# A change to a kernel

A Trainium2 kernel in Tile for eight cores. Each change is traced through the code before it is run; then its result is given, and at the end why.

## The inputs

From the reference program:

~~~python
D_MODEL = 1024
BATCH = 1
SEQ = 1024
DEPTH = 1
HEAD_DIM = 64
NA_HEADS = 8
NA_WIDTH = NA_HEADS * HEAD_DIM
NA_KR_MAX = 8
NA_KC = 16
GRID_W = 64
WG_HEADS = 8
WG_KV_HEADS = 2
WG_WIDTH = WG_HEADS * HEAD_DIM
WG_KV_WIDTH = WG_KV_HEADS * HEAD_DIM
WINDOW = 128
WG_BLOCK = 128
N_EXPERTS = 16
EC_CAPACITY_FACTOR = 2
D_FF = 2048
IN_SPLITS = (NA_WIDTH, NA_WIDTH, NA_WIDTH, WG_WIDTH, WG_KV_WIDTH, WG_KV_WIDTH, D_MODEL, D_MODEL)
IN_WIDTH = sum(IN_SPLITS)
LN_EPS = 1e-5
DN_ALPHA = (2 * DEPTH) ** 0.25
DN_BETA = (8 * DEPTH) ** -0.25
NEG_INF = -1e30
kernel_name = "hybrid_natten_wgqa_ecmoe_deepnorm"
_drawn_inputs = setup_float32
def setup_float32(seed: int = 0) -> dict:
    key = jax.random.key(0)
    ks = jax.random.split(key, 17)
    f = jnp.float32
    nrm = lambda k, shape, s: jax.random.normal(k, shape, f) * s
    L = DEPTH
    return {
        "x": nrm(ks[0], (BATCH, SEQ, D_MODEL), 1.0),
        "w_in": nrm(ks[1], (L, D_MODEL, IN_WIDTH), D_MODEL ** -0.5),
        "b_in": nrm(ks[2], (L, IN_WIDTH), 0.01),
        "rpb": nrm(ks[3], (L, NA_HEADS, 2 * NA_KR_MAX - 1, 2 * NA_KC - 1), 0.02),
        "sink": nrm(ks[4], (L, WG_HEADS), 0.5),
        "w_branch_a": nrm(ks[5], (L, NA_WIDTH, D_MODEL), DN_BETA * NA_WIDTH ** -0.5),
        "w_branch_b": nrm(ks[6], (L, WG_WIDTH, D_MODEL), DN_BETA * WG_WIDTH ** -0.5),
        "w_out": nrm(ks[7], (L, D_MODEL, D_MODEL), DN_BETA * D_MODEL ** -0.5),
        "ln1_g": 1.0 + nrm(ks[8], (L, D_MODEL), 0.02),
        "ln1_b": nrm(ks[9], (L, D_MODEL), 0.01),
        "w_router": nrm(ks[10], (L, D_MODEL, N_EXPERTS), D_MODEL ** -0.5),
        "w_gate": nrm(ks[11], (L, N_EXPERTS, D_MODEL, D_FF), D_MODEL ** -0.5),
        "w_up": nrm(ks[12], (L, N_EXPERTS, D_MODEL, D_FF), D_MODEL ** -0.5),
        "w_down": nrm(ks[13], (L, N_EXPERTS, D_FF, D_MODEL), DN_BETA * D_FF ** -0.5),
        "ln2_g": 1.0 + nrm(ks[14], (L, D_MODEL), 0.02),
        "ln2_b": nrm(ks[15], (L, D_MODEL), 0.01),
    }
def setup_float32(seed=0):
    import zlib
    import numpy as np
    out = dict(_drawn_inputs(seed))
    spreads = {}
    factors = {'b_in': 8.0,
     'rpb': 43.795,
     'sink': 8.0,
     'ln1_g': 2.751,
     'ln1_b': 5.488,
     'ln2_g': 8.262,
     'ln2_b': 16.474}
    for name, (base, spread) in spreads.items():
        noise = np.random.default_rng([zlib.crc32(name.encode()), seed]).standard_normal(out[name].shape)
        drawn = base * np.exp(spread * noise) if base else spread * noise
        out[name] = __import__('jax').numpy.asarray(drawn.astype(out[name].dtype))
    for name, factor in factors.items():
        out[name] = (out[name] * factor).astype(out[name].dtype)
    return out
def setup_inputs():
    return {k: jnp.asarray(v).astype(jnp.bfloat16) for k, v in setup_float32(0).items()}
~~~

## The kernel

This version passes the check below. Lines that stand in the diff are not repeated here, as marked.

~~~python
import numpy as np
import ml_dtypes
from concourse import mybir
import concourse.bass as bass
from concourse.kernels.custom_comms import mesh
BF = mybir.dt.bfloat16
F32 = mybir.dt.float32
I32 = mybir.dt.int32
Op = mybir.AluOpType
Act = mybir.ActivationFunctionType
X = mybir.AxisListType.X
G8 = [list(range(8))]
NEG = -1e30
ALPHA = 2.0 ** 0.25
KS = [0, 8, 24, 32]
def input_shard_spec():
    A = ("core_a", "core_b", "hbm")
    return {
        "w_gate": (None, A, None, None),
        "w_up": (None, A, None, None),
        "w_down": (None, A, None, None),
# ... lines 22 to 42 stand in the diff
    d = np.abs(s - q).astype(np.float32)
    out = np.zeros((8, 128, 384), np.float32)
    for h in range(8):
        out[h] = np.where(d <= 128, -(2.0 ** -(h + 1)) * d, NEG)
    return out
# ... lines 48 to 56 stand in the diff
    c_idx = nc.inline_tensor((1023 - tok).astype(np.int32).reshape(128, 16), name="c_idx")
# ... lines 58 to 64 stand in the diff
    def close(cm):
        cm.__exit__(None, None, None)
    psum_cm = tc.psum_pool(name="ps", bufs=1)
    ps = psum_cm.__enter__()
    def mm_tile(shape=(128, 512), dt=F32, name="mm"):
        return ps.tile(list(shape), dt, name=name, tag="mm", bufs=4)
    def tr_tile(shape=(128, 1024), dt=BF, name="tr"):
        return ps.tile(list(shape), dt, name=name, tag="tr", bufs=2)
    def acc_tile(shape=(128, 512), dt=F32, name="acc"):
        return ps.tile(list(shape), dt, name=name, tag="acc", bufs=2)
    flip = [0]
    def evac(o, i):
        flip[0] ^= 1
        if flip[0]:
# ... lines 79 to 148 stand in the diff
    for e in range(2):
        for j in range(4):
            for n in ("w_gate", "w_up"):
                pieces.append((e, n, j, ins[n][0, e].rearrange("(k p) f -> p k f", p=128)[:, :, 512 * j:512 * (j + 1)]))
        for j in range(4):
            pieces.append((e, "w_down", j, ins["w_down"][0, e].rearrange("(c p) f -> p c f", p=128)[:, 4 * j:4 * (j + 1), :]))
    W = {}
    def load_piece(i, pool, tag):
        e, n, j, src = pieces[i]
        shp = [128, 8, 512] if n != "w_down" else [128, 4, 1024]
        wt = pool.tile(shp, BF, name=f"w{i}", tag=tag)
        h = shp[1] // 2
# ... lines 161 to 276 stand in the diff
        load_piece(i, R2, f"s{i}")
    mixT = B.tile([128, 8, 128], BF, name="mixT")
    for c4 in range(2):
        pa, pb = mm_tile(), mm_tile()
        for c in range(4):
            cc = c4 * 4 + c
            for h in range(8):
                nc.tensor.matmul(pa[:, c * 128:(c + 1) * 128], wab[0:64, h, cc * 128:(cc + 1) * 128], rec[0:64, h, :],
# ... lines 285 to 324 stand in the diff
    nm = B.tile([128, 1], F32, name="nm")
    nc.vector.tensor_reduce(nm[:], pl[:, 0:16], X, Op.max, negate=True)
    aff = B.tile([128, 16], F32, name="aff")
    rsum = B.tile([128, 1], F32, name="rsum")
    nc.scalar.activation(aff[:], pl[:, 0:16], Act.Exp, bias=nm[:], scale=1.0, accum_out=rsum[:])
    rinv = B.tile([128, 1], F32, name="rinv")
    nc.vector.reciprocal(rinv[:], rsum[:])
    nc.vector.tensor_scalar(aff[:], aff[:], rinv[:], None, Op.mult)
    af = P.tile([128, 8, 2], F32, name="af")
    mesh.tile_mesh_alltoall_device(tc, af[:], aff[:].rearrange("p (s f) -> p s f", s=8), replica_groups=G8)
    close(cmB)
    cmL, L = open_pool(name="late", side="right", bufs=1, reuse_waits="tile")
    xall = L.tile([128, 8, 1024], BF, name="xall")
    mesh.tile_mesh_allgather_device(tc, xall[:], x1b[:], "R p f -> S p R f", replica_groups=G8)
    aff16 = af[:].rearrange("p a b -> p (a b)")
    key = P.tile([128, 16], F32, name="key")
    nc.vector.tensor_scalar(key[:], aff16, 1e-30, None, Op.add)
    ki = key[:].bitcast(I32)
    nc.vector.tensor_scalar(ki, ki, -1024, None, Op.bitwise_and)
    nc.vector.tensor_tensor(ki, ki, idx[:], Op.bitwise_or)
    def split3(src, nm):
        a3 = P.tile([128, 3, 16], BF, name=f"a3{nm}")
        r1 = P.tile([128, 16], F32, name=f"r1{nm}")
        r2 = P.tile([128, 16], F32, name=f"r2{nm}")
        nc.vector.tensor_copy(a3[:, 0, :], src)
        nc.vector.tensor_tensor(r1[:], src, a3[:, 0, :], Op.subtract)
        nc.vector.tensor_copy(a3[:, 1, :], r1[:])
        nc.vector.tensor_tensor(r2[:], r1[:], a3[:, 1, :], Op.subtract)
        nc.vector.tensor_copy(a3[:, 2, :], r2[:])
        return a3
    k3 = split3(key[:], "k")
    pt = tr_tile()
# ... lines 357 to 362 stand in the diff
            pm = mm_tile()
            for q in range(4):
                i = (hf * 4 + q) * 2 + e
# ... lines 366 to 388 stand in the diff
                kk = k4 * 4 + k
                for j in range(8):
                    nc.tensor.matmul(pm[:, k * 128:(k + 1) * 128], xall[:, j, kk * 128:(kk + 1) * 128], oh[:, j, e, :],
# ... lines 392 to 399 stand in the diff
            nc.tensor.matmul(pg[:, 0:3], oh[:, j, e, :], g3[:, :, 2 * j + e], start=(j == 0), stop=(j == 7))
        nc.vector.tensor_reduce(gate[:, e:e + 1], pg[:, 0:3], X, Op.add)
        pt = tr_tile()
# ... lines 403 to 409 stand in the diff
    ohA = M.tile([128, 8, 2, 128], BF, name="ohA")
    mesh.tile_mesh_alltoall_device(tc, ohA[:].rearrange("p r e f -> p r (e f)"), ohT[:].rearrange("p r e f -> p r (e f)"),
                                   replica_groups=G8)
# ... lines 413 to 420 stand in the diff
            pg, pu = mm_tile(), mm_tile()
            wg_, wu_ = W[(e, "w_gate", j)], W[(e, "w_up", j)]
            for c in range(4):
                for k in range(8):
                    nc.tensor.matmul(pg[:, c * 128:(c + 1) * 128], wg_[:, k, c * 128:(c + 1) * 128], xinT[:, k, e, :],
                                     start=(k == 0), stop=(k == 7))
            for c in range(4):
                for k in range(8):
                    nc.tensor.matmul(pu[:, c * 128:(c + 1) * 128], wu_[:, k, c * 128:(c + 1) * 128], xinT[:, k, e, :],
                                     start=(k == 0), stop=(k == 7))
            tg = M.tile([128, 512], BF, name="tg", tag="tg", bufs=2)
# ... lines 432 to 459 stand in the diff
~~~

## The check

Each version is built for the chip and then run in the instruction-level simulator with its race detector on. The run must end, and the outputs must be finite and agree with the reference within bounds. A version can fail by a data race, a semaphore race, a deadlock, NaN or inf, wrong values, a read of memory that it has not written, or a refusal by the build. The simulator fills memory that was never written with NaN and refuses most reads of bytes that still belong to an earlier tile. Tile gives a tile its slot at its first write; tiles of one tag take their slots in the order in which the code first writes them, while other ready work may be reordered; a deadlock over slots is found when the kernel is built.

## Change 1, to the kernel above

~~~diff
--- before.py
+++ after.py
@@ -22,21 +22,23 @@
     }
 def _bf(a):
     return np.ascontiguousarray(a).astype(ml_dtypes.bfloat16)
-def _na_mask():
-    m = np.full((128, 8, 12, 32), NEG, np.float32)
-    for h in range(2):
-        for w in range(4):
-            for rr in range(8):
-                for cc in range(16):
-                    r = 8 * h + 7 - rr
-                    c = 16 * w + 15 - cc
-                    r0 = min(max(r - 4, 0), 8)
-                    c0 = min(max(c - 8, 0), 48)
-                    kr = 4 * h + np.arange(12)
-                    kc = KS[w] + np.arange(32)
-                    ok = ((kr >= r0) & (kr < r0 + 8))[:, None] & ((kc >= c0) & (kc < c0 + 16))[None]
-                    m[rr * 16 + cc, h * 4 + w][ok] = 0.0
-    return m.reshape(128, 8 * 384)
+def _na_masks():
+    row = np.full((128, 2, 12), NEG, np.float32)
+    col = np.full((128, 4, 32), NEG, np.float32)
+    for rr in range(8):
+        for cc in range(16):
+            q = rr * 16 + cc
+            for h in range(2):
+                r = 8 * h + 7 - rr
+                r0 = min(max(r - 4, 0), 8)
+                kr = 4 * h + np.arange(12)
+                row[q, h][(kr >= r0) & (kr < r0 + 8)] = 0.0
+            for w in range(4):
+                c = 16 * w + 15 - cc
+                c0 = min(max(c - 8, 0), 48)
+                kc = KS[w] + np.arange(32)
+                col[q, w][(kc >= c0) & (kc < c0 + 16)] = 0.0
+    return np.concatenate([row.reshape(128, 24), col.reshape(128, 128)], 1)
 def _wg_bias():
     q = np.arange(128)[:, None]
     s = np.arange(384)[None] - 128
@@ -48,9 +50,8 @@
 def kernel(tc, ins, outs):
     nc = tc.nc
     out = outs[0]
-    eye = np.eye(128)
-    c_ident = nc.inline_tensor(_bf(np.concatenate([eye, eye[::-1]], 1)), name="c_ident")
-    c_mask = nc.inline_tensor(_bf(_na_mask()), name="c_mask")
+    c_ident = nc.inline_tensor(_bf(np.eye(128)), name="c_ident")
+    c_mask = nc.inline_tensor(_bf(_na_masks()), name="c_mask")
     c_wgb = nc.inline_tensor(_bf(_wg_bias()), name="c_wgb")
     c_iota = nc.inline_tensor(_bf(np.tile(np.arange(128.0)[None], (128, 1))), name="c_iota")
     tok = np.arange(128)[:, None, None] + 128 * np.arange(8)[None, :, None] + np.zeros((1, 1, 2))
@@ -58,7 +59,6 @@
     sel = (np.arange(48)[:, None] % 16 == np.arange(16)[None]).astype(np.float32)
     c_sel = nc.inline_tensor(_bf(sel), name="c_sel")
     rtab_d = nc.dram_tensor("rtab", (24, 64), BF, kind="Internal")
-    pools = []
     def open_pool(**kw):
         cm = tc.sbuf_pool(**kw)
         return cm, cm.__enter__()
@@ -79,70 +79,76 @@
             nc.vector.tensor_copy(o, i)
         else:
             nc.scalar.copy(o, i)
+    fl = lambda a: a.rearrange("p a b -> p (a b)")
     cmP, P = open_pool(name="persist", bufs=1)
     cmR1, R1 = open_pool(name="ring1", bufs=1)
     cmB, B = open_pool(name="poolB", side="right", bufs=1)
     cmA, A = open_pool(name="poolA", bufs=1)
     pid = nc.sync.partition_id()
+    gpid = nc.gpsimd.partition_id()
     xv = ins["x"][0].rearrange("(t p) d -> t p d", p=128)
+    wv = ins["w_in"][0].rearrange("(k p) c -> p k c", p=128)
+    bv = ins["b_in"][0].rearrange("(c o) -> c o", o=1)
+    ident_t = P.tile([128, 128], BF, name="ident")
+    ident = ident_t[:]
+    grow = A.tile([1, 4, 1024], BF, name="grow")
+    rt = A.tile([24, 64], BF, name="rt")
+    nc.gpsimd.memset(rt[:], 0.0)
+    nc.gpsimd.dma_start(out=rt[4:19, 16:47], in_=ins["rpb"][0, bass.ds(gpid, 1)].rearrange("o i j -> (o i) j"))
+    nc.scalar.dma_start(out=ident, in_=c_ident[:, :])
+    for i, n in enumerate(["ln1_g", "ln1_b", "ln2_g", "ln2_b"]):
+        nc.scalar.dma_start(out=grow[:, i, :], in_=ins[n][0:1, :])
     xs = []
+    for t in range(8):
+        xt = A.tile([128, 1024], BF, name=f"x{t}", tag="x", bufs=7)
+        (nc.scalar if t % 2 else nc.sync).dma_start(out=xt[:], in_=xv[t])
+        xs.append(xt)
     wqk = A.tile([128, 8, 384], BF, name="wqk")
-    wv = ins["w_in"][0].rearrange("(k p) c -> p k c", p=128)
-    ident2 = P.tile([128, 256], BF, name="ident2")
-    nc.scalar.dma_start(out=ident2[:], in_=c_ident[:, :])
-    ident, jrev = ident2[:, 0:128], ident2[:, 128:256]
-    for t in range(8):
-        xt = A.tile([128, 1024], BF, name=f"x{t}")
-        (nc.sync if t % 2 else nc.scalar).dma_start(out=xt[:], in_=xv[t])
-        xs.append(xt)
+    wg = A.tile([128, 8, 256], BF, name="wg")
+    bcol = A.tile([128, 3], BF, name="bcol")
+    bgc = A.tile([128, 2], BF, name="bgc")
     kvh = pid // 4
     offs = [pid * 64, pid * 64 + 1536, pid * 64 + 512, kvh * 64 + 2048, pid * 64 + 1024, kvh * 64 + 2176]
     for i, o in enumerate(offs):
         nc.sync.dma_start(out=wqk[:, :, i * 64:(i + 1) * 64], in_=wv[:, :, bass.ds(o, 64)])
-    bcol = A.tile([128, 3], BF, name="bcol")
-    bv = ins["b_in"][0].rearrange("(c o) -> c o", o=1)
-    for i, o in enumerate(offs):
-        nc.sync.dma_start(out=bcol[64 * (i % 2):64 * (i % 2) + 64, i // 2:i // 2 + 1], in_=bv[bass.ds(o, 64), :])
-    rt = A.tile([24, 64], BF, name="rt")
-    nc.vector.memset(rt[:], 0.0)
-    nc.sync.dma_start(out=rt[4:19, 16:47], in_=ins["rpb"][0, bass.ds(pid, 1)].rearrange("o i j -> (o i) j"))
-    nc.sync.dma_start(out=rtab_d[:, :], in_=rt[:])
+    nc.gpsimd.dma_start(out=rtab_d[:, :], in_=rt[:])
     gsk = A.tile([128, 1024], BF, name="gsk")
     for r in range(8):
         src = bass.AP(rtab_d, r * 64, [[1, 16], [1, 1008]])
-        nc.sync.dma_start(out=gsk[r * 16:(r + 1) * 16, 0:1008], in_=src)
-    nmask = A.tile([128, 8, 12, 32], BF, name="nmask")
-    nc.scalar.dma_start(out=nmask[:].rearrange("p a b c -> p (a b c)"), in_=c_mask[:, :])
-    wgb = A.tile([128, 385 + 257], BF, name="wgb")
-    nc.sync.dma_start(out=wgb[:, 0:384], in_=c_wgb[bass.ds(pid, 1)].rearrange("o p k -> (o p) k"))
+        nc.gpsimd.dma_start(out=gsk[r * 16:(r + 1) * 16, 0:1008], in_=src)
+    for i, o in enumerate(offs):
+        nc.sync.dma_start(out=bcol[64 * (i % 2):64 * (i % 2) + 64, i // 2:i // 2 + 1], in_=bv[bass.ds(o, 64), :])
+    for i in range(2):
+        nc.sync.dma_start(out=bgc[:, i:i + 1], in_=bv[bass.ds(pid * 128 + 2304 + 1024 * i, 128), :])
+    nmask = A.tile([128, 152], BF, name="nmask")
+    nc.scalar.dma_start(out=nmask[:], in_=c_mask[:, :])
+    wgb = A.tile([128, 384], BF, name="wgb")
+    nc.sync.dma_start(out=wgb[:], in_=c_wgb[bass.ds(pid, 1)].rearrange("o p k -> (o p) k"))
     skc = A.tile([128, 1], BF, name="skc")
     nc.sync.dma_start(out=skc[:], in_=ins["sink"][0:1, bass.ds(pid, 1)].broadcast_to([128, 1]))
+    for i in range(2):
+        nc.sync.dma_start(out=wg[:, :, i * 128:(i + 1) * 128], in_=wv[:, :, bass.ds(pid * 128 + 2304 + 1024 * i, 128)])
     xo = B.tile([128, 1024], BF, name="xo")
     nc.sync.dma_start(out=xo[:], in_=ins["x"][0, bass.ds(pid * 128, 128), :])
-    wgt = B.tile([128, 8, 2048], BF, name="wgt")
+    wab = B.tile([128, 8, 1024], BF, name="wab")
+    for k in range(0, 8, 4):
+        nc.sync.dma_start(out=wab[0:64, k:k + 4], in_=ins["w_branch_a"][0].rearrange("(h p) d -> p h d", p=64)[:, k:k + 4])
+        nc.sync.dma_start(out=wab[64:128, k:k + 4], in_=ins["w_branch_b"][0].rearrange("(h p) d -> p h d", p=64)[:, k:k + 4])
+    wo = B.tile([128, 8, 1024], BF, name="wo")
     for k in range(0, 8, 2):
-        nc.sync.dma_start(out=wgt[:, k:k + 2, :], in_=wv[:, k:k + 2, 2304:4352])
-    wab = B.tile([128, 8, 1024], BF, name="wab")
-    nc.sync.dma_start(out=wab[0:64], in_=ins["w_branch_a"][0].rearrange("(h p) d -> p h d", p=64))
-    nc.sync.dma_start(out=wab[64:128], in_=ins["w_branch_b"][0].rearrange("(h p) d -> p h d", p=64))
-    wo = B.tile([128, 8, 1024], BF, name="wo")
-    for k in range(0, 8, 4):
-        nc.sync.dma_start(out=wo[:, k:k + 4, :], in_=ins["w_out"][0].rearrange("(k p) d -> p k d", p=128)[:, k:k + 4, :])
-    brow = B.tile([1, 2048], BF, name="brow")
-    nc.scalar.dma_start(out=brow[:], in_=ins["b_in"][0:1, 2304:4352])
+        nc.sync.dma_start(out=wo[:, k:k + 2, :], in_=ins["w_out"][0].rearrange("(k p) d -> p k d", p=128)[:, k:k + 2, :])
     wr = B.tile([128, 8, 16], BF, name="wr")
-    nc.scalar.dma_start(out=wr[:], in_=ins["w_router"][0].rearrange("(k p) e -> p k e", p=128))
-    gb = P.tile([128, 4, 1024], BF, name="gb")
-    for i, n in enumerate(["ln1_g", "ln1_b", "ln2_g", "ln2_b"]):
-        nc.scalar.dma_start(out=gb[:, i, :], in_=ins[n][0:1, :].broadcast_to([128, 1024]))
+    nc.sync.dma_start(out=wr[:], in_=ins["w_router"][0].rearrange("(k p) e -> p k e", p=128))
     iota = P.tile([128, 128], BF, name="iota")
-    nc.scalar.dma_start(out=iota[:], in_=c_iota[:, :])
+    nc.sync.dma_start(out=iota[:], in_=c_iota[:, :])
     idx = P.tile([128, 16], I32, name="idx")
-    nc.scalar.dma_start(out=idx[:], in_=c_idx[:, :])
+    nc.sync.dma_start(out=idx[:], in_=c_idx[:, :])
     sel48 = P.tile([48, 16], BF, name="sel48")
-    nc.scalar.dma_start(out=sel48[:], in_=c_sel[:, :])
+    nc.sync.dma_start(out=sel48[:], in_=c_sel[:, :])
     ones = P.tile([128, 128], BF, name="ones")
     nc.vector.memset(ones[:], 1.0)
+    mhalfc = P.tile([128, 1], BF, name="mhalfc")
+    nc.vector.memset(mhalfc[:], -0.5)
     mhalf = P.tile([128, 1], F32, name="mhalf")
     nc.vector.memset(mhalf[:], -0.5)
     pieces = []
@@ -161,116 +167,144 @@
         nc.sync.dma_start(out=wt[:, 0:h, :], in_=src[:, 0:h, :])
         nc.sync.dma_start(out=wt[:, h:, :], in_=src[:, h:, :])
         W[(e, n, j)] = wt
-    N1, N2 = 2, 9
+    N1, N2 = 4, 11
     for i in range(N1):
         load_piece(i, R1, f"s{i}")
+    gb = P.tile([128, 4, 1024], BF, name="gb")
+    for i in range(4):
+        for hf in range(2):
+            pm = mm_tile()
+            nc.tensor.matmul(pm[:], ones[0:1, :], grow[0:1, i, hf * 512:(hf + 1) * 512], start=True, stop=True)
+            evac(gb[:, i, hf * 512:(hf + 1) * 512], pm[:])
     bna = A.tile([128, 8, 12, 32], BF, name="bna")
+    g2 = A.tile([128, 2, 12, 64], BF, name="g2")
     gv = gsk[:].rearrange("p (i j) -> p i j", j=64)
-    for t in range(8):
-        h, w = t // 4, t % 4
+    for h in range(2):
         i0 = 4 * (1 - h)
-        j0 = 16 + KS[w] - 16 * w
-        nrow = 12
-        nc.gpsimd.tensor_tensor(bna[:, t], gv[:, i0:i0 + nrow, j0:j0 + 32], nmask[:, t], Op.add)
-    nc.gpsimd.tensor_copy(wgb[:, 384:385], skc[:])
-    nc.gpsimd.tensor_copy(wgb[:, 385:641], wgb[:, 0:256])
-    nc.gpsimd.tensor_copy(wgb[:, 641:642], skc[:])
+        nc.gpsimd.tensor_tensor(g2[:, h, :, 0:63], gv[:, i0:i0 + 12, 0:63],
+                                nmask[:, 12 * h:12 * h + 12].unsqueeze(2).broadcast_to([128, 12, 63]), Op.add)
+        for w in range(4):
+            j0 = 16 + KS[w] - 16 * w
+            eng = nc.gpsimd if w % 2 else nc.vector
+            eng.tensor_tensor(bna[:, 4 * h + w], g2[:, h, :, j0:j0 + 32],
+                              nmask[:, 24 + 32 * w:56 + 32 * w].unsqueeze(1).broadcast_to([128, 12, 32]), Op.add)
+    nsk = A.tile([128, 1], F32, name="nsk")
+    nc.vector.tensor_scalar(nsk[:], skc[:], -1.0, None, Op.mult)
+    SW = [A.tile([128, 385], F32, name=f"sw{i}") for i in range(3)]
+    for i in range(3):
+        nc.vector.tensor_copy(SW[i][:, 0:1], nsk[:])
     xT = A.tile([128, 8, 1024], BF, name="xT")
-    for t in range(8):
-        pt = tr_tile()
-        for k in range(8):
-            nc.tensor.transpose(pt[:, k * 128:(k + 1) * 128], xs[t][:, k * 128:(k + 1) * 128], ident)
-        evac(xT[:, :, t * 128:(t + 1) * 128], pt[:].rearrange("p (k c) -> p k c", k=8))
-    qkv = A.tile([128, 3, 1024], BF, name="qkv")
+    kT_ = A.tile([128, 1024], BF, name="kT_")
+    qwg = A.tile([128, 1024], BF, name="qwg")
+    vwT = A.tile([128, 1024], BF, name="vwT")
+    vnT = A.tile([64, 4, 16, 32], BF, name="vnT")
     qna = A.tile([64, 8, 8, 16], BF, name="qna")
+    vwg = A.tile([128, 8, 64], BF, name="vwg")
+    vna = A.tile([128, 4, 4, 64], BF, name="vna")
     for hf in range(2):
+        for t in range(4 * hf, 4 * hf + 4):
+            pt = tr_tile()
+            for k in range(8):
+                nc.tensor.transpose(pt[:, k * 128:(k + 1) * 128], xs[t][:, k * 128:(k + 1) * 128], ident)
+            evac(xT[:, :, t * 128:(t + 1) * 128], pt[:].rearrange("p (k c) -> p k c", k=8))
+        s = slice(hf * 512, (hf + 1) * 512)
         for g in range(3):
             pm = mm_tile()
             for k in range(8):
-                nc.tensor.matmul(pm[:], wqk[:, k, g * 128:(g + 1) * 128], xT[:, k, hf * 512:(hf + 1) * 512],
-                                 start=(k == 0), stop=(k == 7))
+                nc.tensor.matmul(pm[:], wqk[:, k, g * 128:(g + 1) * 128], xT[:, k, s], start=(k == 0), stop=(k == 7))
             if g == 0:
-                nc.vector.tensor_scalar(qna[:, hf * 4:hf * 4 + 4].rearrange("p w r c -> p r w c"),
-                                        pm[0:64].rearrange("p (r w c) -> p r w c", r=8, w=4),
-                                        bcol[0:64, 0:1], 0.125, Op.add, Op.mult)
-                nc.vector.tensor_scalar(qkv[64:128, 0, hf * 512:(hf + 1) * 512], pm[64:128], bcol[64:128, 0:1], 0.125,
-                                        Op.add, Op.mult)
+                for w in range(4):
+                    nc.vector.tensor_scalar(qna[:, hf * 4 + w, ::-1, ::-1],
+                                            pm[0:64].rearrange("p (r w c) -> p r w c", r=8, w=4)[:, :, w, :],
+                                            bcol[0:64, 0:1], 0.125, Op.add, Op.mult)
+                nc.vector.tensor_scalar(qwg[64:128, s], pm[64:128], bcol[64:128, 0:1], 0.125, Op.add, Op.mult)
+            elif g == 1:
+                nc.scalar.activation(kT_[:, s], pm[:], Act.Identity, bias=bcol[:, 1:2], scale=1.0)
             else:
-                nc.vector.tensor_scalar(qkv[:, g, hf * 512:(hf + 1) * 512], pm[:], bcol[:, g:g + 1], None, Op.add)
-    QT, KT, VT = qkv[:, 0, :], qkv[:, 1, :], qkv[:, 2, :]
-    vwg = A.tile([128, 8, 64], BF, name="vwg")
-    pt = tr_tile()
-    for n in range(8):
-        nc.tensor.transpose(pt[:, n * 64:(n + 1) * 64], VT[64:128, n * 128:(n + 1) * 128], ident[64:128, 64:128])
-    nc.vector.tensor_copy(vwg[:].rearrange("p a b -> p (a b)"), pt[:, 0:512])
-    vna = A.tile([128, 16, 64], BF, name="vna")
-    VTg = VT.rearrange("p (r c) -> p r c", c=64)
-    KTg = KT.rearrange("p (r c) -> p r c", c=64)
-    pt = tr_tile()
-    for g in range(4):
+                nc.vector.tensor_scalar(vwT[64:128, s], pm[64:128], bcol[64:128, 2:3], None, Op.add)
+                pv = pm[0:64].rearrange("p (r c) -> p r c", c=64)
+                for w in range(4):
+                    o_ = vnT[:, w, 8 * hf:8 * hf + 8, :]
+                    i_ = pv[:, :, KS[w]:KS[w] + 32]
+                    if w % 2:
+                        nc.scalar.activation(o_, i_, Act.Identity, bias=bcol[0:64, 2:3], scale=1.0)
+                    else:
+                        nc.vector.tensor_scalar(o_, i_, bcol[0:64, 2:3], None, Op.add)
+        pt = tr_tile()
+        for n in range(4):
+            nc.tensor.transpose(pt[:, n * 64:(n + 1) * 64], vwT[64:128, s][:, n * 128:(n + 1) * 128], ident[64:128, 64:128])
         for w in range(4):
-            c = g * 4 + w
-            vst = A.tile([64, 128], BF, name="vst", tag="vst", bufs=4)
-            nc.gpsimd.tensor_copy(vst[:].rearrange("p (a b) -> p a b", a=4), VTg[0:64, 4 * g:4 * g + 4, KS[w]:KS[w] + 32])
-            nc.tensor.transpose(pt[:, c * 64:(c + 1) * 64], vst[:], ident[0:64, 0:64])
-    nc.vector.tensor_copy(vna[:].rearrange("p a b -> p (a b)"), pt[:])
+            for g in range(2):
+                c = 4 + 2 * w + g
+                nc.tensor.transpose(pt[:, c * 64:(c + 1) * 64],
+                                    vnT[:, w, 8 * hf + 4 * g:8 * hf + 4 * g + 4, :].rearrange("p a b -> p (a b)"),
+                                    ident[0:64, 0:64])
+        nc.vector.tensor_copy(fl(vwg[:, 4 * hf:4 * hf + 4]), pt[:, 0:256])
+        nc.scalar.copy(vna[:, :, 2 * hf:2 * hf + 2, :], pt[:, 256:768].rearrange("p (w g d) -> p w g d", w=4, g=2))
+    KTg = kT_[:].rearrange("p (r c) -> p r c", c=64)
     yT = A.tile([128, 1024], BF, name="yT")
     yTg = yT[:].rearrange("p (r c) -> p r c", c=64)
-    def softmax_pv(S, ncol, nkey, vlist, po, dst):
+    def softmax_pT(S, bias, Sx, nkey, sink):
         negm = A.tile([128, 1], F32, name="negm", tag="negm", bufs=4)
-        nc.vector.tensor_reduce(negm[:], S, X, Op.max, negate=True)
+        o = 1 if sink else 0
+        nc.vector.tensor_tensor_reduce(Sx[:, o:o + nkey], S, bias, -1.0, nsk[:] if sink else 3.0e38, Op.add, Op.min, negm[:])
         pr = A.tile([128, 385], BF, name="pr", tag="pr", bufs=4)
         rs = A.tile([128, 1], F32, name="rs", tag="rs", bufs=4)
-        nc.scalar.activation(pr[:, 0:ncol], S, Act.Exp, bias=negm[:], scale=1.0, accum_out=rs[:])
+        nc.scalar.activation(pr[:, 0:o + nkey], Sx[:, 0:o + nkey], Act.Exp, bias=negm[:], scale=-1.0, accum_out=rs[:])
+        dg = A.tile([128, 128], BF, name="dg", tag="dg", bufs=4)
         ri = A.tile([128, 1], F32, name="ri", tag="ri", bufs=4)
         nc.vector.reciprocal(ri[:], rs[:])
-        nc.vector.tensor_scalar(pr[:, 0:nkey], pr[:, 0:nkey], ri[:], None, Op.mult)
-        ptt = tr_tile()
+        nc.gpsimd.tensor_scalar(dg[:], ident, ri[:], None, Op.mult)
+        ptt = mm_tile()
         for j in range(nkey // 128):
-            nc.tensor.transpose(ptt[:, j * 128:(j + 1) * 128], pr[:, j * 128:(j + 1) * 128], ident)
+            nc.tensor.matmul(ptt[:, j * 128:(j + 1) * 128], pr[:, o + j * 128:o + (j + 1) * 128], dg[:], start=True, stop=True)
         pT = A.tile([128, 384], BF, name="pT", tag="pT", bufs=4)
-        nc.scalar.copy(pT[:, 0:nkey], ptt[:, 0:nkey])
-        acc = acc_tile()
-        for j in range(nkey // 128):
-            nc.tensor.matmul(acc[po:po + 64, 0:128], vlist[j], pT[:, j * 128:(j + 1) * 128],
-                             start=(j == 0), stop=(j == nkey // 128 - 1))
-        nc.vector.tensor_copy(dst, acc[po:po + 64, 0:128] if po else acc[0:64, 0:128].rearrange("p (r c) -> p r c", c=16))
-    for t in range(8):
-        n = t
-        lo, hi = max(n - 1, 0), min(n + 1, 7)
-        nkey = (hi - lo + 1) * 128
-        S = mm_tile()
-        bs = wgb[:, 0:385] if n not in (0, 7) else (wgb[:, 128:385] if n == 0 else wgb[:, 385:642])
-        nc.tensor.matmul(S[:, 0:nkey + 1], ident, bs, start=True, stop=False)
-        nc.tensor.matmul(S[:, 0:nkey], QT[64:128, n * 128:(n + 1) * 128], KT[64:128, lo * 128:lo * 128 + nkey],
-                         start=False, stop=True)
-        softmax_pv(S[:, 0:nkey + 1], nkey + 1, nkey, [vwg[:, b, :] for b in range(lo, hi + 1)], 64,
-                   yT[64:128, n * 128:(n + 1) * 128])
-        h, w = t // 4, t % 4
-        S = mm_tile()
-        nc.tensor.matmul(S[:, 0:384], jrev, bna[:, t].rearrange("p a b -> p (a b)"), start=True, stop=False)
-        nc.tensor.matmul(S[:, 0:384].rearrange("p (a b) -> p a b", b=32), qna[:, t].rearrange("p r c -> p (r c)"),
-                         KTg[0:64, 4 * h:4 * h + 12, KS[w]:KS[w] + 32], start=False, stop=True)
-        softmax_pv(S[:, 0:384], 384, 384, [vna[:, (h + j) * 4 + w, :] for j in range(3)], 0,
-                   yTg[0:64, 8 * h:8 * h + 8, 16 * w:16 * w + 16])
+        evac(pT[:, 0:nkey], ptt[:, 0:nkey])
+        return pT
+    th = A.tile([128, 8, 2, 128], BF, name="th")
+    thR = B.tile([128, 8, 2, 128], BF, name="thR")
+    def gate_block(g, hf):
+        pm = tr_tile((128, 512), F32)
+        for k in range(8):
+            nc.tensor.matmul(pm[:], wg[:, k, g * 128:(g + 1) * 128], xT[:, k, hf * 512:(hf + 1) * 512],
+                             start=(k == 0), stop=(k == 7))
+        nc.scalar.activation(th[:, 4 * hf:4 * hf + 4, g, :], pm[:].rearrange("p (a b) -> p a b", a=4), Act.Tanh,
+                             bias=bgh[:, g:g + 1], scale=0.5)
+    bgh = A.tile([128, 2], F32, name="bgh")
+    nc.vector.tensor_scalar(bgh[:], bgc[:], 0.5, None, Op.mult)
+    for h in range(2):
+        accN, accW = acc_tile(), acc_tile()
+        for w in range(4):
+            n = 4 * h + w
+            lo, hi = max(n - 1, 0), min(n + 1, 7)
+            nkey = (hi - lo + 1) * 128
+            b0 = 128 if n == 0 else 0
+            SN, S = mm_tile(), mm_tile()
+            nc.tensor.matmul(SN[:, 0:384].rearrange("p (a b) -> p a b", b=32), qna[:, n].rearrange("p r c -> p (r c)"),
+                             KTg[0:64, 4 * h:4 * h + 12, KS[w]:KS[w] + 32], start=True, stop=True)
+            nc.tensor.matmul(S[:, 0:nkey], qwg[64:128, n * 128:(n + 1) * 128], kT_[64:128, lo * 128:lo * 128 + nkey],
+                             start=True, stop=True)
+            SNx = A.tile([128, 384], F32, name="snx", tag="snx", bufs=3)
+            pN = softmax_pT(SN[:, 0:384], bna[:, n].rearrange("p a b -> p (a b)"), SNx, 384, False)
+            pW = softmax_pT(S[:, 0:nkey], wgb[:, b0:b0 + nkey], SW[n % 3], nkey, True)
+            for j in range(3):
+                nc.tensor.matmul(accN[0:64, w * 128:(w + 1) * 128], vna[:, w, h + j, :], pN[:, j * 128:(j + 1) * 128],
+                                 start=(j == 0), stop=(j == 2))
+            for j in range(nkey // 128):
+                nc.tensor.matmul(accW[64:128, w * 128:(w + 1) * 128], vwg[:, lo + j, :], pW[:, j * 128:(j + 1) * 128],
+                                 start=(j == 0), stop=(j == nkey // 128 - 1))
+            if w % 2 == 1 and h == 0:
+                gate_block(0, w // 2)
+                gate_block(1, w // 2)
+        for w in range(4):
+            nc.vector.tensor_copy(yTg[0:64, 8 * h:8 * h + 8, 16 * w:16 * w + 16],
+                                  accN[0:64, w * 128:(w + 1) * 128].rearrange("p (r c) -> p r c", c=16)[:, ::-1, ::-1])
+        nc.scalar.copy(yT[64:128, h * 512:(h + 1) * 512], accW[64:128, :])
+        if h == 0:
+            mesh.tile_mesh_alltoall_device(tc, thR[:].rearrange("p r g f -> p r (g f)"),
+                                           th[:].rearrange("p r g f -> p r (g f)"), replica_groups=G8)
     rec = B.tile([128, 8, 128], BF, name="rec")
     mesh.tile_mesh_alltoall_device(tc, rec[:], yT[:].rearrange("p (s f) -> p s f", s=8), replica_groups=G8)
-    xoT = B.tile([128, 8, 128], BF, name="xoT")
-    pt = tr_tile()
-    for k in range(8):
-        nc.tensor.transpose(pt[:, k * 128:(k + 1) * 128], xo[:, k * 128:(k + 1) * 128], ident)
-    nc.vector.tensor_copy(xoT[:].rearrange("p a b -> p (a b)"), pt[:])
-    th = B.tile([128, 16, 128], BF, name="th")
-    for c4 in range(4):
-        pm = mm_tile()
-        for c in range(4):
-            cc = c4 * 4 + c
-            for k in range(8):
-                nc.tensor.matmul(pm[:, c * 128:(c + 1) * 128], wgt[:, k, cc * 128:(cc + 1) * 128], xoT[:, k, :],
-                                 start=(k == 0), stop=False)
-            nc.tensor.matmul(pm[:, c * 128:(c + 1) * 128], brow[0:1, cc * 128:(cc + 1) * 128], ones[0:1, :],
-                             start=False, stop=True)
-        nc.scalar.activation(th[:, c4 * 4:c4 * 4 + 4, :].rearrange("p a b -> p (a b)"), pm[:], Act.Tanh, scale=0.5)
     close(cmA)
     cmR2, R2 = open_pool(name="ring2", bufs=1, reuse_waits="tile")
     for i in range(N1, N1 + N2):
@@ -285,40 +319,43 @@
                                  start=(h == 0), stop=(h == 7))
                 nc.tensor.matmul(pb[:, c * 128:(c + 1) * 128], wab[64:128, h, cc * 128:(cc + 1) * 128], rec[64:128, h, :],
                                  start=(h == 0), stop=(h == 7))
-        ta = B.tile([128, 512], BF, name="ta", tag="ta", bufs=2)
-        tb = B.tile([128, 512], BF, name="tb", tag="tb", bufs=2)
-        fl = lambda a: a.rearrange("p a b -> p (a b)")
-        nc.vector.scalar_tensor_tensor(ta[:], fl(th[:, c4 * 4:c4 * 4 + 4, :]), 1.0, pa[:], Op.add, Op.mult)
-        nc.vector.scalar_tensor_tensor(tb[:], fl(th[:, 8 + c4 * 4:8 + c4 * 4 + 4, :]), 1.0, pb[:], Op.add, Op.mult)
-        nc.vector.tensor_tensor(fl(mixT[:, c4 * 4:c4 * 4 + 4, :]), ta[:], tb[:], Op.add)
+        ta = B.tile([128, 4, 128], BF, name="ta", tag="ta", bufs=2)
+        tb = B.tile([128, 4, 128], BF, name="tb", tag="tb", bufs=2)
+        v4 = lambda a: a[:].rearrange("p (a b) -> p a b", a=4)
+        nc.vector.scalar_tensor_tensor(ta[:], thR[:, c4 * 4:c4 * 4 + 4, 0, :], 1.0, v4(pa), Op.add, Op.mult)
+        nc.vector.scalar_tensor_tensor(tb[:], thR[:, c4 * 4:c4 * 4 + 4, 1, :], 1.0, v4(pb), Op.add, Op.mult)
+        nc.vector.tensor_tensor(mixT[:, c4 * 4:c4 * 4 + 4, :], ta[:], tb[:], Op.add)
     res = B.tile([128, 1024], F32, name="res")
-    st = B.tile([128, 2, 6], F32, name="st")
-    for hf in range(2):
+    st = B.tile([128, 4, 6], F32, name="st")
+    for hf in range(4):
+        s = slice(hf * 256, (hf + 1) * 256)
         py = acc_tile()
         for k in range(8):
-            nc.tensor.matmul(py[:], mixT[:, k, :], wo[:, k, hf * 512:(hf + 1) * 512], start=(k == 0), stop=(k == 7))
-        nc.vector.scalar_tensor_tensor(res[:, hf * 512:(hf + 1) * 512], xo[:, hf * 512:(hf + 1) * 512], 2.0 * ALPHA, py[:],
-                                       Op.mult, Op.add)
-        nc.vector.bn_stats(st[:, hf, :], res[:, hf * 512:(hf + 1) * 512])
-    def ln(pool, src, stats, eps, gi, dst, nm):
+            nc.tensor.matmul(py[:, 0:256], mixT[:, k, :], wo[:, k, s], start=(k == 0), stop=(k == 7))
+        nc.vector.scalar_tensor_tensor(res[:, s], xo[:, s], 2.0 * ALPHA, py[:, 0:256], Op.mult, Op.add)
+        nc.vector.bn_stats(st[:, hf, :], res[:, s])
+    def ln(pool, src, stats, eps, gi, dst, nm, done=None):
         mv = pool.tile([128, 2], F32, name=f"mv{nm}")
         nc.vector.bn_aggr(mv[:], stats)
         ve = pool.tile([128, 1], F32, name=f"ve{nm}")
         nc.vector.tensor_scalar(ve[:], mv[:, 1:2], eps, None, Op.add)
         rstd = pool.tile([128, 1], F32, name=f"rstd{nm}")
         nc.gpsimd.tensor_tensor(rstd[:], ve[:], mhalf[:], Op.pow)
-        for hf in range(2):
-            s = slice(hf * 512, (hf + 1) * 512)
-            nc.vector.tensor_scalar(src[:, s], src[:, s], mv[:, 0:1], rstd[:], Op.subtract, Op.mult)
-            nc.vector.tensor_tensor(src[:, s], src[:, s], gb[:, gi, s], Op.mult)
-            nc.vector.tensor_tensor(dst[:, s], src[:, s], gb[:, gi + 1, s], Op.add)
+        sl = [slice(0, 512), slice(512, 1024)]
+        for s in sl:
+            nc.vector.scalar_tensor_tensor(src[:, s], src[:, s], mv[:, 0:1], gb[:, gi, s], Op.subtract, Op.mult)
+        for i, s in enumerate(sl):
+            nc.vector.scalar_tensor_tensor(dst(i), src[:, s], rstd[:], gb[:, gi + 1, s], Op.mult, Op.add)
+            if done:
+                done(i)
     x1b = P.tile([128, 1024], BF, name="x1b")
-    ln(B, res, st[:].rearrange("p a b -> p (a b)"), 4e-5, 0, x1b, "1")
+    ln(B, res, fl(st[:]), 4e-5, 0, lambda i: x1b[:, 512 * i:512 * i + 512], "1")
     x1T = B.tile([128, 8, 128], BF, name="x1T")
     pt = tr_tile()
     for k in range(8):
         nc.tensor.transpose(pt[:, k * 128:(k + 1) * 128], x1b[:, k * 128:(k + 1) * 128], ident)
-    nc.vector.tensor_copy(x1T[:].rearrange("p a b -> p (a b)"), pt[:])
+    nc.vector.tensor_copy(fl(x1T[:, 0:4]), pt[:, 0:512])
+    nc.scalar.copy(fl(x1T[:, 4:8]), pt[:, 512:1024])
     pl = acc_tile()
     for k in range(8):
         nc.tensor.matmul(pl[:, 0:16], x1T[:, k, :], wr[:, k, :], start=(k == 0), stop=(k == 7))
@@ -357,6 +394,8 @@
     nc.tensor.transpose(pt[0:48, 0:128], k3[:].rearrange("p a b -> p (a b)"), ident)
     kT = P.tile([48, 128], BF, name="kT")
     nc.vector.tensor_copy(kT[:], pt[0:48, 0:128])
+    nkey = P.tile([128, 16], F32, name="nkey")
+    nc.vector.tensor_scalar(nkey[:], key[:], -1.0, None, Op.mult)
     krow = L.tile([128, 2, 1024], F32, name="krow")
     for e in range(2):
         for hf in range(2):
@@ -366,23 +405,35 @@
                 nc.tensor.matmul(pm[:, q * 128:(q + 1) * 128], sel48[:, i:i + 1].broadcast_to([48, 128]), kT[:],
                                  start=True, stop=True)
             evac(krow[:, e, hf * 512:(hf + 1) * 512], pm[:])
+    ACT_T, POOL_T = (2, 4, 6), (0,)
+    radj = P.tile([128, 8], F32, name="radj")
+    for t in range(8):
+        nc.gpsimd.memset(radj[:, t:t + 1], 64.0 * len(ACT_T) - (0.5 if t in ACT_T else 0.0))
     oh = P.tile([128, 8, 2, 128], BF, name="oh")
+    xinT = P.tile([128, 8, 2, 128], BF, name="xinT")
+    gate = P.tile([128, 2], F32, name="gate")
+    ghalf = P.tile([128, 2], F32, name="ghalf")
+    ohT = P.tile([128, 8, 2, 128], BF, name="ohT")
+    g3 = None
     for e in range(2):
         cs = []
         for t in range(8):
             ct = L.tile([128, 1024], BF, name=f"c{e}_{t}")
-            nc.vector.tensor_scalar(ct[:], krow[:, e, :], key[:, 2 * t + e:2 * t + e + 1], None, Op.is_lt)
+            sc = slice(2 * t + e, 2 * t + e + 1)
+            if t in ACT_T:
+                nc.scalar.activation(ct[:], krow[:, e, :], Act.Sign, bias=nkey[:, sc], scale=1.0)
+            else:
+                (nc.gpsimd if t in POOL_T else nc.vector).tensor_scalar(ct[:], krow[:, e, :], key[:, sc], None, Op.is_lt)
             cs.append(ct)
         pr = acc_tile()
         for j in range(8):
             for t in range(8):
-                nc.tensor.matmul(pr[:, j:j + 1], cs[t][:, j * 128:(j + 1) * 128], ones[:, 0:1], start=(t == 0), stop=(t == 7))
+                nc.tensor.matmul(pr[:, j:j + 1], cs[t][:, j * 128:(j + 1) * 128],
+                                 mhalfc[:] if t in ACT_T else ones[:, 0:1], start=(t == 0), stop=(t == 7))
         rank = P.tile([128, 8], F32, name=f"rank{e}")
-        nc.vector.tensor_copy(rank[:], pr[:, 0:8])
+        nc.vector.tensor_tensor(rank[:], pr[:, 0:8], radj[:], Op.add)
         for j in range(8):
             nc.vector.tensor_scalar(oh[:, j, e, :], iota[:], rank[:, j:j + 1], None, Op.is_equal)
-    xinT = P.tile([128, 8, 2, 128], BF, name="xinT")
-    for e in range(2):
         for k4 in range(2):
             pm = mm_tile()
             for k in range(4):
@@ -392,8 +443,6 @@
                                      start=(j == 0), stop=(j == 7))
             evac(xinT[:, k4 * 4:k4 * 4 + 4, e, :], pm[:].rearrange("p (a b) -> p a b", a=4))
     g3 = split3(aff16, "g")
-    gate = P.tile([128, 2], F32, name="gate")
-    ohT = P.tile([128, 8, 2, 128], BF, name="ohT")
     for e in range(2):
         pg = acc_tile()
         for j in range(8):
@@ -403,7 +452,6 @@
         for j in range(8):
             nc.tensor.transpose(pt[:, j * 128:(j + 1) * 128], oh[:, j, e, :], ident)
         nc.vector.tensor_copy(ohT[:, :, e, :], pt[:].rearrange("p (a b) -> p a b", a=8))
-    ghalf = P.tile([128, 2], F32, name="ghalf")
     nc.vector.tensor_scalar(ghalf[:], gate[:], 0.5, None, Op.mult)
     close(cmL)
     cmM, M = open_pool(name="moe", side="right", bufs=1, reuse_waits="tile")
@@ -413,8 +461,9 @@
     for i in range(N1 + N2, 24):
         s = i % (N1 + N2)
         load_piece(i, R1 if s < N1 else R2, f"s{s}")
-    oe = M.tile([128, 2, 1024], BF, name="oe")
-    oall = [M.tile([128, 8, 1024], BF, name=f"oall{e}") for e in range(2)]
+    oe = M.tile([128, 2, 2, 512], BF, name="oe")
+    oall = {}
+    pc = [None, None]
     for e in range(2):
         hT = M.tile([128, 16, 128], BF, name="hT", tag="hT", bufs=2)
         for j in range(4):
@@ -432,28 +481,34 @@
             nc.scalar.activation(tg[:], pg[:], Act.Tanh, scale=0.5)
             sg = M.tile([128, 512], BF, name="sg", tag="sg", bufs=2)
             nc.vector.scalar_tensor_tensor(sg[:], tg[:], 1.0, pg[:], Op.add, Op.mult)
-            nc.vector.tensor_tensor(hT[:, 4 * j:4 * j + 4, :].rearrange("p a b -> p (a b)"), sg[:], pu[:], Op.mult)
+            nc.vector.tensor_tensor(fl(hT[:, 4 * j:4 * j + 4, :]), sg[:], pu[:], Op.mult)
+        if e == 1:
+            for hf in range(2):
+                pc[hf] = tr_tile((128, 512), F32)
+                for r in range(8):
+                    nc.tensor.matmul(pc[hf][:], ohA[:, r, 0, :], oall[(0, hf)][:, r, :], start=(r == 0), stop=False)
         for hf in range(2):
             po = acc_tile()
             for c in range(16):
                 nc.tensor.matmul(po[:], hT[:, c, :], W[(e, "w_down", c // 4)][:, c % 4, hf * 512:(hf + 1) * 512],
                                  start=(c == 0), stop=(c == 15))
-            nc.scalar.activation(oe[:, e, hf * 512:(hf + 1) * 512], po[:], Act.Copy, scale=ghalf[:, e:e + 1])
-        mesh.tile_mesh_allgather_device(tc, oall[e][:], oe[:, e, :], "R p f -> S p R f", replica_groups=G8)
+            nc.scalar.activation(oe[:, e, hf, :], po[:], Act.Copy, scale=ghalf[:, e:e + 1])
+            oall[(e, hf)] = M.tile([128, 8, 512], BF, name=f"oall{e}{hf}", tag=f"oall{e}{hf}")
+            mesh.tile_mesh_allgather_device(tc, oall[(e, hf)][:], oe[:, e, hf, :], "R p f -> S p R f", replica_groups=G8)
     r2 = M.tile([128, 1024], F32, name="r2")
     st2 = M.tile([128, 2, 6], F32, name="st2")
     for hf in range(2):
         s = slice(hf * 512, (hf + 1) * 512)
-        pc = acc_tile()
-        for e in range(2):
-            for r in range(8):
-                nc.tensor.matmul(pc[:], ohA[:, r, e, :], oall[e][:, r, s], start=(e == 0 and r == 0), stop=(e == 1 and r == 7))
-        nc.vector.scalar_tensor_tensor(r2[:, s], x1b[:, s], ALPHA, pc[:], Op.mult, Op.add)
+        for r in range(8):
+            nc.tensor.matmul(pc[hf][:], ohA[:, r, 1, :], oall[(1, hf)][:, r, :], start=False, stop=(r == 7))
+        nc.vector.scalar_tensor_tensor(r2[:, s], x1b[:, s], ALPHA, pc[hf][:], Op.mult, Op.add)
         nc.vector.bn_stats(st2[:, hf, :], r2[:, s])
-    ob = M.tile([128, 1024], BF, name="ob")
-    ln(M, r2, st2[:].rearrange("p a b -> p (a b)"), 1e-5, 2, ob, "2")
-    fin = M.tile([128, 8, 1024], BF, name="fin")
-    mesh.tile_mesh_allgather_device(tc, fin[:], ob[:], "R p f -> S p R f", replica_groups=G8)
-    nc.scalar.dma_start(out=out[0].rearrange("(r p) d -> p r d", p=128), in_=fin[:])
+    ob = [M.tile([128, 512], BF, name=f"ob{i}") for i in range(2)]
+    ov = out[0].rearrange("(r p) d -> p r d", p=128)
+    def send(i):
+        fin = M.tile([128, 8, 512], BF, name=f"fin{i}", tag=f"oall0{i}")
+        mesh.tile_mesh_allgather_device(tc, fin[:], ob[i][:], "R p f -> S p R f", replica_groups=G8)
+        nc.scalar.dma_start(out=ov[:, :, 512 * i:512 * i + 512], in_=fin[:])
+    ln(M, r2, fl(st2[:]), 1e-5, 2, lambda i: ob[i][:], "2", send)
     for c in (cmM, cmR2, cmR1, cmP, psum_cm):
         close(c)
~~~

### Trace

1. Hunks in order.
 - The mask becomes two factors, `row` (128×24) and `col` (128×128); `nmask` is now [128,152].
 - `jrev` goes; `ident` is [128,128].
 - Loads: `x` gets a tag with 7 slots, and new tiles are `grow`, `wg`, `bgc`. The relative-bias loads move to the gpsimd queue.
 - Ring counts go from 2/9 to 4/11.
 - `gb` is built by K=1 matmuls. `bna` is built through `g2`.
 - Projections write `qna` reversed, `kT_`, `qwg`, `vwT`, `vnT`. Softmax uses `tensor_tensor_reduce` and a diagonal matmul.
 - Gates are computed sharded and exchanged into `thR`.
 - `ln` is fused; `res` is built in quarters.
 - Rank is computed partly with Sign on ScalarE and partly on GpSimd.
 - Expert outputs are gathered in halves; `pc` lives in the `tr` tag; `fin` shares the tags `oall00`/`oall01`.

2. Slots of `x`. Does x7 deadlock, being issued on the scalar queue before the scalar evacuations of `gb`? x7 needs x0's slot, which is freed by the transposes of x0. The `gb` matmuls precede those and need scalar `evac` work through the four `mm` slots. A slot is given at the first write, and other ready work may go ahead, so the `evac` copies are not held behind x7. The transposes of x0 need only `ident` and x0. This closes.

3. Mask and bias indices. `gsk` partition q = rr·16+cc receives `rtab` from offset r·64 + cc, so gsk[q,i,j] = rtab[i+rr, j+cc].
 For h=0, i0=4: key row a has table row a+rr+4, which agrees with kr−r+7+4. For w=0,1,2,3, j0 is 16, 8, 8, 0. Row and column masks add to −1e30 or −2e30, both finite in bf16. The values wanted are right.

4. Bytes read for `g2`. The write is `out=gsk[r * 16:(r + 1) * 16, 0:1008]`, in a tile of 1024 columns. The only other lines naming `gsk` are its allocation and `gv`; no memset is printed for it.
 The read is `gv[:, i0:i0 + 12, 0:63]`.
 - h=1, i0=0: rows 0..11, last column 11·64+62 = 766. Written.
 - h=0, i0=4: rows 4..15. Row 14 ends at 958. Row 15 covers columns 960..1022.
 Columns 1008..1022, fifteen per partition, are read and never written.
 The old read was `gv[:, i0:i0 + nrow, j0:j0 + 32]`, with j0+32 at most 48, so its last column was 15·64+47 = 1007. The 1008 was an exact fit for that read, and the new width of 63 breaks it.

5. Do those values matter later? `bna` takes `g2[:, h, :, j0:j0 + 32]`, columns up to 47, so the unwritten part (g2 row 11, columns 48..62) is not consumed. The outputs would stay finite. The read itself is still executed by the gpsimd add, on every schedule. The bytes are NaN in the simulator, and the check names a read of memory that was not written as a failure.

6. Softmax algebra. Sx = −(S+bias); the min starts at −sink or 3e38; `negm` is minus the maximum; `scale=-1.0` restores the sign. SW column 0 holds −sink and `pr` column 0 is its share, skipped by o=1. `dg` scales by 1/sum through the matmul. One PSUM input only (S). `dg` on GpSimd reads SBUF only. Closes.

7. Reversal. `qna[:, hf * 4 + w, ::-1, ::-1]` places row r at 7−r and column c at 15−c, as the bias assumes. The `accN` read `[:, ::-1, ::-1]` undoes it. Whether the slicing accepts a negative step is not shown by a printed line; the Trainium skill allows step −1 in its mode conditions.

8. PSUM. mm 4 + tr 2 + acc 2 = 8 banks. `accN` and `accW` hold both acc slots for one h; `gate_block` uses `tr`.
 The four column groups in `accN` each start with `start=True`. The Trainium skill's PSUM page says first_mm clears bits, not data, over the bank × quadrants. Group w is finished when w+1 starts, so nothing is lost.
 `pc` takes both tr slots to the end, and no later line asks for `tr`. Its group is continued with `start=False` in its own bank. Closes.

9. Gates. wg columns 2304+1024·i+128·pid match the splits. `th` is fully written at w=1 and w=3 of h=0, before the exchange. `thR[:, r, g, :]` holds dims of block r for this core's tokens, as `mixT` expects. `bgh` is written before the loop. Closes.

10. Rank. is_lt = (1−sign)/2; three tiles give 192, and self equality gives an extra 0.5, removed for j in ACT_T. `mhalfc` is −0.5. Closes.

11. Space, in bytes per partition, rounding tiles to 32.
 - P about 24,512; R1 32,768; B about 53,856.
 - A: grow 8,192, x 14,336, wqk 6,144, wg 4,096, gsk 2,048, bna 6,144, g2 3,072, SW about 4,640, xT 16,384, kT_/qwg/vwT 6,144, vnT 4,096, qna/vna/yT 6,144, vwg 1,024, pr 3,200, pT 3,072, dg 1,024, th 4,096, snx 4,608, small ones about 1,760. About 100,224.
 Sum about 211,360 against about 212,800. It fits by roughly 1.4 KB, if nothing unseen is added.
 Later phases: R2 adds 90,112; with B about 201,250, with L about 204,740, with M about 207,000. All fit.

12. Rings and tail. Pieces 15..23 map to slots 0..8, names s0..s8, in R1 below 4 and R2 above; all are 8 KiB. `fin` takes the slot of `oall[(0, i)]` after its `pc` matmuls, the last readers. `ln` with `done` sends half 0 after `ob[0]` is written. Closes.

13. ScalarE bias `bcol[:, 1:2]` is bf16. The Trainium skill lists per-partition pointers for bias but does not say the dtype is restricted; this stays open as a smaller build risk.

14. Weighing. The certain fault is step 4: the gpsimd add for h=0 reads gsk columns 1008..1022, which nothing writes, early in the run. The build risks, the tight space and the bf16 bias, are only possible. The forecast is a failure by a read of unwritten memory. The remaining chance of passing rests on the NaN staying in g2 columns that nobody consumes.

Verdict before the run: it reads memory that it has not written, or goes out of bounds (chance of passing: 17 in 100).

### Result

The version read memory that it had not written, or went out of bounds.

~~~text
concourse.bass_interp.WorkerFailure: Worker process crashed during simulation: 1 (exit code 1), 2 (exit code 1), 3 (exit code 1), 4 (exit code 1), 5 (exit code 1), 6 (exit code 1), 7 (exit code 1), 8 (exit code 1)
Worker 1 raised RuntimeError: Attempt to read data for sbuf tensor gsk_150 (id: 21) accessed memory that's partially uninitialized
(The other workers' errors are in this exception's `raised`, and on stderr.)
~~~

## Trying a fix

Step 4 of the trace found it: `gsk_150` in worker 1's message is tile `gsk`, whose columns 1008 to 1022 the `g2` add reads at h=0. Width 48 ends at column 1007 and covers every `bna` window, as step 5 shows, so no further bytes are needed.

~~~diff
--- before.py
+++ after.py
@@ -182,6 +182,6 @@
     for h in range(2):
         i0 = 4 * (1 - h)
-        nc.gpsimd.tensor_tensor(g2[:, h, :, 0:63], gv[:, i0:i0 + 12, 0:63],
-                                nmask[:, 12 * h:12 * h + 12].unsqueeze(2).broadcast_to([128, 12, 63]), Op.add)
+        nc.gpsimd.tensor_tensor(g2[:, h, :, 0:48], gv[:, i0:i0 + 12, 0:48],
+                                nmask[:, 12 * h:12 * h + 12].unsqueeze(2).broadcast_to([128, 12, 48]), Op.add)
         for w in range(4):
             j0 = 16 + KS[w] - 16 * w
~~~

At h=0 the last column read becomes 15·64+47 = 1007, inside the written 1008. The largest `j0` is 16, so `bna` reads `g2` only up to column 47, all written. No tile, slot or byte total changes. The build already succeeded, but the run stopped early, so a race or a wrong value in the later gates, ranking or gathers could still show. A pass is more likely than not. Chance of passing: 80 in 100.

The patched version failed with a data race.

~~~text
concourse.bass_interp.WorkerRaceCondition: Worker process crashed during simulation: 1 (exit code 1), 2 (exit code 1), 3 (exit code 1), 4 (exit code 1), 5 (exit code 1), 6 (exit code 1), 7 (exit code 1), 8 (exit code 1)
Worker 1 raised bass_rust.PsumBankConflict: PSUM bank conflict (core 0): PE WRITE(tr_344) and the earlier PE WRITE(tr_344) both use PSUM bank 5, partitions 0-31, and nothing orders them: the earlier instruction is PE instruction #136 and engine PE is only synchronized with PE instructions through #128. PSUM collision: two Tensor Engine matmuls from different row tiles (stationary operands at SBUF partitions 64 and 0, tiling mode 64x128) write the same PSUM bank quadrant (partitions 0-127 and 0-127) without ordering. The PE array runs different row tiles of one tiling mode concurrently; on trn2 [cut]
[cut]
~~~

### A second try, on top of the first

The first try's fault is gone, as `gsk` is no longer named; a fault it hid now shows. Worker 1 reports two TensorE writes of `tr_344`, bank 5, with stationary operands at partitions 64 and 0, the earlier being #136, ordered only through #128. The change put both transpose sets in one `pt`: `vwT[64:128, s]` into columns 0:256, then `vnT`, at 0, into 256:768. With 4 `mm` banks first, bank 5 is likely a `tr` slot. The columns are disjoint, but Tile leaves TensorE accesses to one bank in queue order, and the Trainium skill's PSUM page says different row tiles collide there. Each set needs its own tile. A second `tr_tile()` restores that; the `pa`/`pb` and `SN`/`S` pairs already have separate tiles.

~~~diff
--- before.py
+++ after.py
@@ -234,12 +234,13 @@
         for n in range(4):
             nc.tensor.transpose(pt[:, n * 64:(n + 1) * 64], vwT[64:128, s][:, n * 128:(n + 1) * 128], ident[64:128, 64:128])
+        ptn = tr_tile()
         for w in range(4):
             for g in range(2):
-                c = 4 + 2 * w + g
-                nc.tensor.transpose(pt[:, c * 64:(c + 1) * 64],
+                c = 2 * w + g
+                nc.tensor.transpose(ptn[:, c * 64:(c + 1) * 64],
                                     vnT[:, w, 8 * hf + 4 * g:8 * hf + 4 * g + 4, :].rearrange("p a b -> p (a b)"),
                                     ident[0:64, 0:64])
         nc.vector.tensor_copy(fl(vwg[:, 4 * hf:4 * hf + 4]), pt[:, 0:256])
-        nc.scalar.copy(vna[:, :, 2 * hf:2 * hf + 2, :], pt[:, 256:768].rearrange("p (w g d) -> p w g d", w=4, g=2))
+        nc.scalar.copy(vna[:, :, 2 * hf:2 * hf + 2, :], ptn[:, 0:512].rearrange("p (w g d) -> p w g d", w=4, g=2))
     KTg = kT_[:].rearrange("p (r c) -> p r c", c=64)
     yT = A.tile([128, 1024], BF, name="yT")
~~~

Each `tr` tile now receives one row tile, and two live tiles never share a bank. `ptn` uses the existing two slots, so PSUM stays at 8 banks; each slot returns after its single evacuation, which closes no waiting cycle. The 8 transposes of 64 columns fill the 512 that are read. The run so far reached only the projections, so faults in the softmax, rank or tail code may still be hidden. Chance of passing: 80 in 100.

The patched version passed the check.

The run confirms both hunks in the simulator, with its race detector on; it was not run on a chip. The patch cures both faults: no unwritten byte of `gsk` is read, and each `tr` tile gets one row tile. It gives up packing both transpose sets into one bank, so `ptn` takes another turn in the two slots. The first fault could also be mended at the `gsk` DMA, by widening 1008 to 1023 on both sides; the last element read, 448+15+1022 = 1485, lies inside the 1536 of `rtab_d`. That variant was not run.

## Why change 1 failed

Two rules decide the case. The first is the check's: every byte that an elementwise add reads must have been written, whether or not a later line uses the result. The starting kernel kept it because each slice ended at `j0+32`, at most 48.

The second is the Trainium skill's PSUM page: TensorE writes from different row tiles of one tiling mode into one bank and quadrant can collide when nothing orders them, and disjoint columns do not help. Tile adds only queue order between them. The starting kernel kept this rule by calling `tr_tile()` again before the second set of transposes.

On a chip the stray bytes would go only into `g2` row 11, columns 48 to 62, for h=0. Nothing reads those columns and the add is elementwise, so by the code the outputs would not change; not run. The second fault is of another kind: on a chip such a collision raises an error or gives wrong data.

The trace in hindsight. The forecast was right for the right cause of the first failure. Step 4 decided it, and step 5 rightly found the surplus unused.

Step 8's "Closes" overlooked the second fault. It counted banks and accumulation groups but not the row tiles that write one bank. The run after the first try reported that hazard, and the patched version, with `ptn`, passed.

Step 11's figure for SW is short: 385 F32 values are 1,540 bytes, which round to 1,568, so three tiles take 4,704 and not about 4,640. The sum becomes 211,424 and the margin about 1,400 bytes, so the conclusion that it fits stands. The run reached simulation, so the build accepted the layout, the reversed slices of step 7 and the bf16 bias of step 13. Step 2 rested on the scheduler's freedom to reorder; the run shows no slot deadlock at build.

To carry over. When a change widens a slice read from a buffer filled by a partial-width DMA, compute the last flat column of the last row for every loop trip and compare it with the last column written, even if the surplus is never used. When a change packs TensorE outputs into one PSUM tile, compare the start partitions of their stationary operands too: writes from different row tiles of one tiling mode to one bank and quadrant need a real ordering between them, and since Tile gives only queue order, the simple way is a PSUM tile for each row tile.
